# A change to a kernel

A Trainium2 kernel in raw Bass. Each change is traced through the code before it is run; then its result is given, and at the end why.

## The inputs

From the reference program:

~~~python
D_MODEL = 2048
BATCH = 1
SEQ = 256
DEPTH = 1
MLA_HEADS = 8
MLA_Q_RANK = 512
MLA_KV_RANK = 512
MLA_NOPE_DIM = 128
MLA_ROPE_DIM = 64
MLA_V_DIM = 128
FOX_HEADS = 8
FOX_HEAD_DIM = 128
D_FF = 5632
CONV_WIDTH = 3
Q_BLOCK = 128
ROPE_THETA = 10000.0
NORM_EPS = 1e-6
IN_SPLITS = (
    MLA_Q_RANK,
    MLA_KV_RANK,
    MLA_ROPE_DIM,
    FOX_HEADS * FOX_HEAD_DIM,
    FOX_HEADS * FOX_HEAD_DIM,
    FOX_HEADS * FOX_HEAD_DIM,
    FOX_HEADS,
    D_MODEL,
    D_MODEL,
)
D_IN = int(sum(IN_SPLITS))
SPLIT_IDX = [int(v) for v in np.cumsum(IN_SPLITS)[:-1]]
kernel_name = "hybrid_mla_fox_convffn_gated_merge"
_drawn_inputs = setup_inputs
def setup_inputs(seed: int = 0) -> dict:
    key = jax.random.key(seed)
    ks = jax.random.split(key, 20)
    def dense(k, shape, fan_in):
        return jax.random.normal(k, shape, jnp.float32) * fan_in ** -0.5
    def gain(k, n):
        return 1.0 + 0.02 * jax.random.normal(k, (DEPTH, n), jnp.float32)
    x = jax.random.normal(ks[0], (BATCH, SEQ, D_MODEL), jnp.float32)
    offset = jax.random.randint(ks[1], (BATCH, 1), 0, 4096)
    positions = (offset + jnp.arange(SEQ)[None, :]).astype(jnp.int32)
    return {
        "x": x,
        "positions": positions,
        "norm_mix": gain(ks[2], D_MODEL),
        "w_in": dense(ks[3], (DEPTH, D_MODEL, D_IN), D_MODEL),
        "b_forget": 3.0 + 0.5 * jax.random.normal(ks[4], (DEPTH, FOX_HEADS), jnp.float32),
        "norm_q_a": gain(ks[5], MLA_Q_RANK),
        "w_uq": dense(ks[6], (DEPTH, MLA_Q_RANK, MLA_HEADS * (MLA_NOPE_DIM + MLA_ROPE_DIM)), MLA_Q_RANK),
        "norm_kv_a": gain(ks[7], MLA_KV_RANK),
        "w_ukv": dense(ks[8], (DEPTH, MLA_KV_RANK, MLA_HEADS * (MLA_NOPE_DIM + MLA_V_DIM)), MLA_KV_RANK),
        "w_proj_mla": dense(ks[9], (DEPTH, MLA_HEADS * MLA_V_DIM, D_MODEL), MLA_HEADS * MLA_V_DIM),
        "w_proj_fox": dense(ks[10], (DEPTH, FOX_HEADS * FOX_HEAD_DIM, D_MODEL), FOX_HEADS * FOX_HEAD_DIM),
        "w_out": dense(ks[11], (DEPTH, D_MODEL, D_MODEL), D_MODEL),
        "norm_ffn": gain(ks[12], D_MODEL),
        "w_ffn_in": dense(ks[13], (DEPTH, D_MODEL, 2 * D_FF), D_MODEL),
        "w_conv": dense(ks[14], (DEPTH, CONV_WIDTH, 2 * D_FF), CONV_WIDTH),
        "b_conv": 0.02 * jax.random.normal(ks[15], (DEPTH, 2 * D_FF), jnp.float32),
        "w_ffn_out": dense(ks[16], (DEPTH, D_FF, D_MODEL), D_FF),
        "norm_final": 1.0 + 0.02 * jax.random.normal(ks[17], (D_MODEL,), jnp.float32),
    }
def setup_inputs(seed=0):
    import zlib
    import numpy as np
    out = dict(_drawn_inputs(seed))
    spreads = {}
    factors = {'norm_mix': 7.502,
     'norm_q_a': 8.0,
     'norm_kv_a': 8.0,
     'norm_ffn': 3.93,
     'b_conv': 3.925,
     'norm_final': 2.826}
    for name, (base, spread) in spreads.items():
        noise = np.random.default_rng([zlib.crc32(name.encode()), seed]).standard_normal(out[name].shape)
        drawn = base * np.exp(spread * noise) if base else spread * noise
        out[name] = __import__('jax').numpy.asarray(drawn.astype(out[name].dtype))
    for name, factor in factors.items():
        out[name] = (out[name] * factor).astype(out[name].dtype)
    return out
~~~

## The kernel

This version passes the check below. Parts that the changes do not touch are left out, as marked.

~~~python
import math
from contextlib import ExitStack
import numpy as np
import concourse.bass as bass
from concourse import mybir
from concourse.alu_op_type import AluOpType as ALU
P = 128
S = 256
D = 2048
NB = S // P
KD = D // P
RANK = 512
KR = RANK // P
H = 8
# ... lines 15 to 17 left out
FF = 5632
KF = FF // P
# ... lines 20 to 24 left out
COL_CQ, COL_CKV, COL_KROPE = 0, RANK, 2 * RANK
# ... lines 26 to 29 left out
RAW_SLOTS = 4
SPLIT_SLOTS = 4
CHUNK = 2048
PIECE = CHUNK // 2
SCORES = 3 * P
KIB = 1024
class Phase:
    def __init__(self, before, trips, widths, dmas=None):
        self.trips, self.widths, self.chunks = trips, widths, len(widths)
        dmas = dmas or [1] * self.chunks
        self.chunk0 = before.chunk0 + before.trips * before.chunks if before else 0
        self.offset = (before.offset + before.chunks) % RAW_SLOTS if before else 0
        base = before.landed_after if before else [0] * RAW_SLOTS
        self.per_body = [0] * RAW_SLOTS
        self.local = []
        for c in range(self.chunks):
            self.per_body[self.slot(c)] += 16 * dmas[c]
            self.local.append(base[self.slot(c)] + self.per_body[self.slot(c)])
        self.landed_after = [b + trips * n for b, n in zip(base, self.per_body)]
    def slot(self, c):
        return (self.offset + c) % RAW_SLOTS
    def landed(self, i, c):
        return i * self.per_body[self.slot(c)] + self.local[c]
    def piece(self, i, p):
        return i * (2 * self.chunks) + (2 * self.chunk0 + p + 1)
    def split_slot(self, p):
        return (2 * self.chunk0 + p) % SPLIT_SLOTS
    def freed(self, i, c):
        seam = self.chunks % RAW_SLOTS
        distance = seam if self.trips > 1 and seam and c < seam else RAW_SLOTS
        if isinstance(i, int) and 2 * (self.chunk0 + i * self.chunks + c - distance + 1) <= 0:
            return None
        return i * (2 * self.chunks) + 2 * (self.chunk0 + c - distance + 1)
MISC = ROPE + H
FOX_W, UKV_W, UQ_W, MISC_W = 2 * 3 * HD, 2 * 2 * HD, 2 * HD, KD // 2 * MISC
LATENT = Phase(None, 1, [PIECE] * 4 + [MISC_W] + [PIECE] * 4, [1] * 4 + [2] + [1] * 4)
PROJ0 = Phase(LATENT, 1, [PIECE] + [FOX_W] * 4 + [UKV_W, UQ_W], [KR] + [3] * 4 + [1, 1])
HEAD_CHUNKS, HEAD_DMAS = [PIECE] * 4 + [FOX_W] * 4 + [UKV_W, UQ_W], [1] * 4 + [3] * 4 + [1] * 2
HEAD_PIECES = 2 * len(HEAD_CHUNKS)
HEADS = Phase(PROJ0, (H - 2) // 2, HEAD_CHUNKS * 2, HEAD_DMAS * 2)
SEVENTH = Phase(HEADS, 1, HEAD_CHUNKS, HEAD_DMAS)
LAST = Phase(SEVENTH, 1, [PIECE] * 4)
MERGE = Phase(LAST, 4, [PIECE] * 4)
OUT = Phase(MERGE, 2, [PIECE] * 8)
FFN_IN = Phase(OUT, FF // 512, [PIECE] * 8, [2] * 8)
FFN_OUT = Phase(FFN_IN, 2, [PIECE] * 22)
READ_A = {MERGE: 1}
READ_B = {MERGE: 1 + H}
for _phase, _before in ((OUT, MERGE), (FFN_IN, OUT), (FFN_OUT, FFN_IN)):
    READ_A[_phase] = READ_A[_before] + _before.trips
# ... lines 80 to 86 stand in the diff
    def body(self, i, per_body, base=None):
        if base is not None:
            self.base = base
        self.i, self.per_body, self.n = i, per_body, 0
    def done(self, instruction):
        self.n += 1
        instruction.then_inc(self.sem, 1)
    def wait(self, back=0):
        self.engine.wait_ge(self.sem, self.i * self.per_body + (self.base + self.n - back))
# ... lines 96 to 98 left out
def hybrid_layer(nc, x, positions, norm_mix, w_in, b_forget, norm_q_a, w_uq, norm_kv_a, w_ukv, w_proj_mla,
                 w_proj_fox, w_out, norm_ffn, w_ffn_in, w_conv, b_conv, w_ffn_out, norm_final, y):
# ... lines 101 to 103 left out
    with ctx:
        base = 16512
        RAW_AT = base
        SPLIT_AT = RAW_AT + 32 * KIB
        XT_AT = SPLIT_AT + 32 * KIB
        BIG_AT = XT_AT + 32 * KIB
        RES_AT = BIG_AT + 88 * KIB
        SMALL_AT = RES_AT + 16 * KIB
        small = [SMALL_AT]
        def at(name, shape, offset, dtype=F32):
            return nc.alloc_sbuf_tensor_at(name, shape, dtype, offset=offset)
        def keep(name, shape, dtype=F32):
            t = at(name, shape, small[0], dtype)
            small[0] += -(-4 * int(np.prod(shape[1:])) // 32) * 32
            return t
        raw = [at(f"raw_{s}", [P, CHUNK], RAW_AT + s * 8 * KIB) for s in range(RAW_SLOTS)]
        w_hi = [at(f"w_hi_{s}", [P, PIECE], SPLIT_AT + s * 8 * KIB, F32R) for s in range(SPLIT_SLOTS)]
        w_lo = [at(f"w_lo_{s}", [P, PIECE], SPLIT_AT + s * 8 * KIB + 4 * KIB, F32R) for s in range(SPLIT_SLOTS)]
        xT_hi = at("xT_hi", [P, KD, S], XT_AT, F32R)
        xT_lo = at("xT_lo", [P, KD, S], XT_AT + 16 * KIB, F32R)
        gain_final = at("gain_final", [P, D], XT_AT)
        y_out = at("y_out", [P, NB, D], XT_AT + 8 * KIB)
        squares_y = at("squares_y", [P, 2, NB, 512], XT_AT + 24 * KIB)
        x_in = at("x_in", [P, NB, D], BIG_AT)
# ... lines 128 to 135 stand in the diff
        cT_hi = at("cT_hi", [P, 2, KR, S], BIG_AT + 32 * KIB, F32R)
        cT_lo = at("cT_lo", [P, 2, KR, S], BIG_AT + 40 * KIB, F32R)
        stage = [BIG_AT + 48 * KIB]
        def staged(name, shape, dtype=F32):
            t = at(name, shape, stage[0], dtype)
# ... lines 141 to 159 left out
        ident = at("ident", [P, P], BIG_AT + 87 * KIB + 512)
# ... lines 161 to 165 left out
        aT_hi = at("aT_hi", [P, KF, S], BIG_AT, F32R)
        aT_lo = at("aT_lo", [P, KF, S], BIG_AT + 44 * KIB, F32R)
        oT = at("oT", [P, 2, H, S], RES_AT)
        h = at("h", [P, NB, D], RES_AT)
        early = [RES_AT]
        def early_at(name, shape, dtype=F32):
            t = at(name, shape, early[0], dtype)
            early[0] += -(-4 * int(np.prod(shape[1:])) // 32) * 32
            return t
        upto = early_at("upto", [P, S])
        inv_freq = early_at("inv_freq", [P, HALF])
        pos_i = early_at("pos_i", [P, NB], I32)
        pos = early_at("pos", [P, NB])
        ang, turns, redu = (early_at(n, [P, 2, NB, HALF]) for n in ("ang", "turns", "redu"))
        bf = early_at("bf", [P, H])
        zf, zabs, zexp, zln, nlf = (early_at(n, [P, NB, H]) for n in ("zf", "zabs", "zexp", "zln", "nlf"))
        k_rot = early_at("k_rot", [P, NB, ROPE])
# ... lines 183 to 190 stand in the diff
        conv_now = keep("conv_now", [P, 2, 4, 2, 2])
        ss = keep("ss", [P, NB, 4])
        var, root, rstd, newt = (keep(n, [P, NB]) for n in ("var", "root", "rstd", "newt"))
# ... lines 194 to 196 left out
        q_rot_all = at("q_rot_all", [P, NB, H, ROPE], small[0])
        hidden = keep("hidden", [P, 2, 2, S])
        assert small[0] <= nc.sbuf_usable_end, small[0] - nc.sbuf_usable_end
        bank = ctx.enter_context(nc.psum_tensor("bank", [P, 8, 512], F32))
        th = bank[:, 4, :].rearrange("p (t s) -> p t s", s=S)
        def sem(name):
            return ctx.enter_context(nc.semaphore(name))
        def sems(*names):
            return [sem(n) for n in names]
        raw_landed = [sem(f"raw_landed_{s}") for s in range(RAW_SLOTS)]
# ... lines 207 to 217 stand in the diff
        nlf_ready, cumq_done, cumq_read, wide_ready, decay_done, decay_read = sems(
            "nlf_ready", "cumq_done", "cumq_read", "wide_ready", "decay_done", "decay_read")
        class Norm:
            def __init__(self, n):
                self.squared, self.varied, self.rooted, self.scaled, self.turned, self.hi, self.lo = sems(
                    *(f"{n}_{m}" for m in ("squared", "varied", "rooted", "scaled", "turned", "hi", "lo")))
        norm_x, norm_h, norm_cq, norm_ckv, norm_y = (Norm(n) for n in ("x", "h", "cq", "ckv", "y"))
        fox_hi, fox_lo, mla_hi, mla_lo, qrope_ready, qrot_ready, v_turned, bank5_hi, bank7_hi, bank5_lo, bank7_lo = \
            sems("fox_hi", "fox_lo", "mla_hi", "mla_lo", "qrope_ready", "qrot_ready", "v_turned", "bank5_hi",
                 "bank7_hi", "bank5_lo", "bank7_lo")
        misc_copied, misc_turned, diag_ready, wide_rstd, spread_ready = sems(
            "misc_copied", "misc_turned", "diag_ready", "wide_rstd", "spread_ready")
        q_products = sem("q_products")
        fox_by_token, gates_by_token, hidden_by_token = sems("fox_by_token", "gates_by_token", "hidden_by_token")
        scores_done, shifted, expd, normed, p_turned, p_hi, p_lo, o_done, o_read = (
            sems(f"{n}_fox", f"{n}_mla") for n in
            ("scores_done", "shifted", "expd", "normed", "p_turned", "p_hi", "p_lo", "o_done", "o_read"))
        o_split_hi, o_split, merged, m_hi, m_lo = sems("o_split_hi", "o_split", "merged", "m_hi", "m_lo")
        taps_on, first_tap, th_ready, act_ready, a_hi, a_lo = sems(
            "taps_on", "first_tap", "th_ready", "act_ready", "a_hi", "a_lo")
        last_product, last_added = sems("last_product", "last_added")
        y_ready = sems("y_ready_block_0", "y_ready_block_1_left", "y_ready_block_1_right")
# ... lines 240 to 242 left out
        w_in_v, w_uq_v, w_ukv_v, w_pm_v, w_pf_v, w_out_v, w_fi_v, w_fo_v = (
            tiled(w) for w in (w_in, w_uq, w_ukv, w_proj_mla, w_proj_fox, w_out, w_ffn_in, w_ffn_out))
        @block.sync
        def _(sp):
            def load(phase, i, c, *parts):
                slot, freed = phase.slot(c), phase.freed(i, c)
                if freed is not None:
                    sp.wait_ge(lo_done, freed)
                k, n = parts[0].shape[1:]
                wide = len(parts) * n
                rows = raw[slot][:, 0:k * wide].rearrange("p (k n) -> p k n", k=k)
                for t, part in enumerate(parts):
                    sp.dma_start(rows[:, :, t * n:(t + 1) * n], part).then_inc(raw_landed[slot], 16)
            def load_proj(phase, i, c0, j):
                if phase is PROJ0:
                    slot, of_heads = phase.slot(0), w_uq_v.rearrange("p k (h n) -> p k h n", h=H)
                    sp.wait_ge(lo_done, phase.freed(0, 0))
                    for k in range(KR):
                        sp.dma_start(raw[slot][:, k * H * ROPE:(k + 1) * H * ROPE].rearrange("p (h n) -> p h n", h=H),
                                     of_heads[:, k, :, HD:HD + ROPE]).then_inc(raw_landed[slot], 16)
                    c0 += 1
                for c in range(4):
                    load(phase, i, c0 + c, *(w_in_v[:, 4 * c:4 * c + 4, bass.ds(j * HD + (COL_FQ + t * H * HD), HD)]
                                             for t in range(3)))
                load(phase, i, c0 + 4, w_ukv_v[:, :, bass.ds(j * (2 * HD), 2 * HD)])
                load(phase, i, c0 + 5, w_uq_v[:, :, bass.ds(j * (HD + ROPE), HD)])
# ... lines 269 to 291 stand in the diff
            sp.wait_ge(lo_done, LATENT.freed(0, 4))
            misc = raw[LATENT.slot(4)][:, 0:2 * MISC_W].rearrange("p (k n) -> p k n", k=KD)
            for at0, col, n in ((0, COL_KROPE, ROPE), (ROPE, COL_F, H)):
                sp.dma_start(misc[:, :, at0:at0 + n], w_in_v[:, :, col:col + n]).then_inc(
                    raw_landed[LATENT.slot(4)], 16)
            for c in range(4):
                load(LATENT, 0, 5 + c, w_in_v[:, 4 * c:4 * c + 4, COL_CKV:COL_CKV + RANK])
            load_proj(PROJ0, 0, 0, 0)
            with sp.Fori(0, HEADS.trips) as i:
                for half in range(2):
                    c0 = half * len(HEAD_CHUNKS)
                    load_gate(HEADS, i, c0, i * 2 + half)
                    load_proj(HEADS, i, c0 + 4, i * 2 + (half + 1))
# ... lines 305 to 307 left out
            with sp.Fori(0, MERGE.trips) as i:
# ... lines 309 to 311 left out
            sp.wait_ge(o_read[1], H)
            sp.dma_start(x_again[:, :, :], x[0].rearrange("(b p) d -> p b d", p=P)).then_inc(x_again_landed, 16)
# ... lines 314 to 322 left out
            for i in range(FFN_OUT.trips):
                for c in range(22):
                    k0 = 4 * (c % 11)
                    load(FFN_OUT, i, c, w_fo_v[:, k0:k0 + 4, bass.ds(i * 1024 + c // 11 * 512, 512)])
                    if i == 0 and c == 8:
                        sp.wait_ge(piece_used, FFN_IN.piece(FFN_IN.trips - 1, 15))
                        sp.dma_start(gain_final[:, :], norm_final.partition_broadcast(P)).then_inc(gain_landed, 16)
            sp.wait_ge(y_ready[0], 1)
            sp.dma_start(y[0, 0:P, :], y_out[:, 0, :]).then_inc(y_landed, 16)
            for half in range(2):
                cols = slice(half * (D // 2), (half + 1) * (D // 2))
                sp.wait_ge(y_ready[1 + half], 1)
                sp.dma_start(y[0, P:S, cols], y_out[:, 1, cols]).then_inc(y_landed, 16)
            sp.wait_ge(y_landed, 3 * 16)
# ... lines 337 to 341 left out
        def _(pool):
            nc.gpsimd.memset(ident[:, :], 0.0).then_inc(pool_chain, 1)
            nc.gpsimd.memset(upto[:, :], 1.0).then_inc(pool_chain, 1)
# ... lines 345 to 347 left out
            nc.gpsimd.affine_select(out=ident[:, :], in_=ident[:, :], compare_op=ALU.not_equal, fill=1.0, base=0,
                                    pattern=[[-1, P]], channel_multiplier=1).then_inc(tables_built, 1)
            nc.gpsimd.affine_select(out=upto[:, 0:P], in_=upto[:, 0:P], compare_op=ALU.is_ge, fill=0.0, base=0,
                                    pattern=[[1, P]], channel_multiplier=-1).then_inc(tables_built, 1)
            for diagonal in (0, 2 * P):
                block_of = mask[:, diagonal:diagonal + P]
                nc.gpsimd.affine_select(out=block_of, in_=block_of, compare_op=ALU.is_ge, fill=MASKED, base=0,
                                        pattern=[[-1, P]], channel_multiplier=1).then_inc(tables_built, 1)
# ... lines 356 to 361 stand in the diff
        def tiles_of(first, tiles):
            return bank[:, first:first + 2, :].rearrange("p b (t s) -> p (b t) s", s=S)[:, 0:tiles, :]
        def spread_bank(k):
# ... lines 365 to 367 left out
        def latent_bank(first):
            return lambda k: bank[:, first + k // 2, k % 2 * S:k % 2 * S + S]
        @block.scalar
# ... lines 371 to 377 stand in the diff
                nc.scalar.activation(w_hi[s][:, 0:n], raw[phase.slot(c)][:, p % 2 * n:p % 2 * n + n],
                                     ACT.Copy).then_inc(hi_done, 1)
            def turned_hi(norm, source, gain, out, tiles, at_once=False):
                for k in tiles:
                    act.wait_ge(norm.turned, KR if at_once else k + 1)
                    nc.scalar.activation(out(k), source(k), ACT.Copy,
                                         scale=gain_T[:, gain + k:gain + k + 1]).then_inc(norm.hi, 1)
            def take_root(norm, blocks=slice(0, NB), n=1):
# ... lines 386 to 388 left out
            def warm_up(function):
                warmed.append(function)
                nc.scalar.activation(spare[:, len(warmed) - 1:len(warmed)], ident[:, 0:1], function)
# ... lines 392 to 394 left out
            def latent_squares(norm, first, done):
                act.wait_ge(piece_used, done)
                for b in range(NB):
                    nc.scalar.activation(junk[:, b * RANK:(b + 1) * RANK], bank[:, first + b, :], ACT.Square,
# ... lines 399 to 424 stand in the diff
            latent_squares(norm_cq, 2, LATENT.piece(0, 7))
            take_root(norm_cq)
            for p in range(12, 14):
                split_hi(LATENT, 0, p)
            act.wait_ge(piece_used, LATENT.piece(0, 9))
            nc.scalar.activation(misc_T[:, :], bank[0:MISC, 4, 0:S], ACT.Copy).then_inc(misc_copied, 1)
            spread_rstd(5, 1)
            for p in range(14, 16):
                split_hi(LATENT, 0, p)
            turned_hi(norm_cq, latent_bank(6), 2 * KD, lambda k: cT_hi[:, 0, k, :], range(KR), at_once=True)
# ... lines 435 to 438 left out
            for p in range(16, 18):
                split_hi(LATENT, 0, p)
# ... lines 441 to 519 left out
            def merged_hi(n):
                act.wait_ge(merged, n)
                panel = bass.ds((n - 1) * 4, 4)
                nc.scalar.activation(mT_hi[:, panel, :], gates[:, bass.ds((n - 1) * 4 + KD, 4), :], ACT.Copy, scale=0.5).then_inc(m_hi, 1)
# ... lines 524 to 530 left out
            def residual_squares(norm, pair, read, panel):
                squares = squares_h if norm is norm_h else squares_y
                act.wait_ge(pair_read[pair], read)
                for b in range(NB):
                    last = nc.scalar.activation(squares[:, pair, b, :],
                                                h[:, b, panel * 512:panel * 512 + 512], ACT.Square,
                                                accum_out=ss[:, b, panel:panel + 1])
                last.then_inc(norm.squared, 1)
# ... lines 539 to 612 left out
            for b in range(NB):
                act.wait_ge(last_added, b + 1)
                nc.scalar.activation(squares_y[:, 1, b, :], h[:, b, D - 512:D], ACT.Square,
                                     accum_out=ss[:, b, 3:4]).then_inc(norm_y.squared, 1)
# ... lines 617 to 621 left out
        def _(dve):
            chain = Chain(dve, dve_chain)
            def split_lo(phase, i, p):
                c, n, s = p // 2, phase.widths[p // 2], phase.split_slot(p)
                dve.wait_ge(hi_done, phase.piece(i, p))
                nc.vector.tensor_tensor(w_lo[s][:, 0:n], raw[phase.slot(c)][:, p % 2 * n:p % 2 * n + n],
                                        w_hi[s][:, 0:n].bitcast(F32), ALU.subtract).then_inc(lo_done, 1)
            def reciprocal_root(norm, squares, panels, width, out=rstd, ready=None, within=None, blocks=slice(0, NB),
                                n=1):
                dve.wait_ge(norm.squared, squares)
# ... lines 632 to 659 left out
            def by_token(tiles, count, ready):
                nc.vector.tensor_tensor(tiles, tiles, rstd_wide[:, :].unsqueeze(1).to_broadcast([P, count, S]),
                                        ALU.mult).then_inc(ready, 1)
            def turned_lo(norm, source, gain, hi, lo, tiles, at_once=False):
                for k in tiles:
                    dve.wait_ge(norm.hi, KR if at_once else k + 1)
                    nc.vector.scalar_tensor_tensor(out=lo(k), in0=source(k), scalar=gain_T[:, gain + k:gain + k + 1],
                                                   in1=hi(k).bitcast(F32), op0=ALU.mult,
                                                   op1=ALU.subtract).then_inc(norm.lo, 1)
            def rotary_products(b, source, heads, scale=None):
                pairs = source.rearrange("p (t f) -> p t f", f=HALF)
                for table, product in ((cos_t, rot_a), (sin_t, rot_b)):
                    out = product[:, b, 0:heads * ROPE].rearrange("p (t f) -> p t f", f=HALF)
                    factor = table[:, b, :].unsqueeze(1).to_broadcast([P, 2 * heads, HALF])
                    if scale is None:
                        last = nc.vector.tensor_tensor(out, pairs, factor, ALU.mult)
                    else:
# ... lines 677 to 689 stand in the diff
            chain.link(nc.vector.tensor_copy(pos[:, :], pos_i[:, :]))
            for b in range(NB):
                for t in range(2):
# ... lines 693 to 702 left out
            for bits in (5, 13, 21, None):
                part = rest if bits is None else math.floor(rest * 2.0 ** bits) / 2.0 ** bits
# ... lines 705 to 708 left out
                    in1=source[:, :, :, :].rearrange("p a b f -> p (a b f)"), op0=ALU.mult, op1=ALU.add))
                source = redu
            chain.link(nc.vector.tensor_scalar(redu[:, 1, :, :], redu[:, 1, :, :], math.pi / 2, None, ALU.add))
# ... lines 712 to 725 stand in the diff
                split_lo(LATENT, 0, p)
            reciprocal_root(norm_cq, NB, 1, RANK, within=rstd_x)
            for b in range(NB):
                last = nc.vector.tensor_scalar(cq_n[:, b, :], bank[:, 2 + b, :], rstd[:, b:b + 1], None, ALU.mult)
            last.then_inc(pair_read[1], 1)
            for p in range(12, 16):
                split_lo(LATENT, 0, p)
            turned_lo(norm_cq, latent_bank(6), 2 * KD, lambda k: cT_hi[:, 0, k, :], lambda k: cT_lo[:, 0, k, :],
                      range(KR), at_once=True)
            dve.wait_ge(misc_turned, 1)
            dve.wait_ge(bf_landed, 16)
            dve.wait_ge(tables_ready, 1)
            def misc_of(b, cols):
                return bank[:, 5, b * MISC + cols.start:b * MISC + cols.stop]
            for b in range(NB):
                last = nc.vector.scalar_tensor_tensor(out=zf[:, b, :], in0=misc_of(b, slice(ROPE, MISC)),
# ... lines 742 to 746 left out
            for b in range(NB):
                last = rotary_products(b, misc_of(b, slice(0, ROPE)), 1, rstd_x)
# ... lines 749 to 753 left out
            split_lo(LATENT, 0, 16)
            split_lo(LATENT, 0, 17)
            dve.wait_ge(f_exp, 2)
            nc.vector.tensor_tensor(nlf[:, :, :], nlf[:, :, :], zln[:, :, :], ALU.add).then_inc(nlf_ready, 1)
            for p in range(2):
                split_lo(PROJ0, 0, p)
            dve.wait_ge(kr_hi_ready, 1)
            nc.vector.tensor_tensor(kr_lo[:, :], bank[0:ROPE, 6, 0:S], kr_hi[:, :].bitcast(F32),
                                    ALU.subtract).then_inc(kr_ready, 1)
            split_lo(PROJ0, 0, 2)
# ... lines 764 to 783 stand in the diff
                                                       ALU.mult)
# ... lines 785 to 793 stand in the diff
                return nc.vector.tensor_tensor(lo[:, :, :].rearrange("p a b -> p (a b)"), source,
                                               hi[:, :, :].rearrange("p a b -> p (a b)").bitcast(F32), ALU.subtract)
            def stage_fox_lo(n):
# ... lines 797 to 910 left out
            def add_residual(pair, done, source, panel):
                dve.wait_ge(piece_used, done)
                cols = slice(panel * 512, panel * 512 + 512)
# ... lines 914 to 924 left out
            for i in range(OUT.trips):
                for p in range(16):
                    if i == 0 and p == 4:
                        merge_panel(MERGE.trips, MERGE.piece(MERGE.trips - 1, 7), lambda: split_lo(OUT, 0, 4))
                        dve.wait_ge(x_again_landed, 16)
# ... lines 930 to 951 left out
            def hidden_panel(i, b, n, between):
                chain.body(n - 1, PANEL_STEPS, before_ffn)
                nc.vector.tensor_copy(conv_now[:, b, :, :, :],
                                      conv_T[:, :, :, bass.ds((n - 1) * 2, 2)]).then_inc(taps_on, 1)
# ... lines 956 to 976 left out
                tiles = bass.ds((n - 1) * 2, 2)
# ... lines 978 to 994 left out
            def gain_panel(panel, blocks=range(NB)):
# ... lines 996 to 999 left out
                cols = slice(panel * 512, panel * 512 + 512)
# ... lines 1001 to 1003 left out
            for i in range(FFN_OUT.trips):
# ... lines 1005 to 1009 left out
                else:
# ... lines 1011 to 1013 left out
                    dve.wait_ge(gain_landed, 16)
# ... lines 1015 to 1023 left out
            for b in range(NB):
# ... lines 1025 to 1031 left out
                cols = slice(0, D // 2 if b else D)
# ... lines 1033 to 1035 left out
        def _(pe):
# ... lines 1037 to 1057 left out
            def moving_tiles(phase, p, k0, wide, outs, xk, k_last):
                def run():
                    for kk in range(2):
                        k = k0 + kk
                        for b in range(NB):
                            hi, lo = xk(k)
                            last = product(outs(b), (hi[:, b * P:(b + 1) * P], lo[:, b * P:(b + 1) * P]),
                                           weights(phase, p, kk * wide, wide), k == 0, k == k_last)
                    return last
                return run
            def xk(k):
                return xT_hi[:, k, :], xT_lo[:, k, :]
            def turn(norm, source, target, tiles):
                for k in tiles:
                    if k >= 4:
                        pe.wait_ge(norm.lo, k - 3)
                    for b in range(NB):
                        last = nc.tensor.transpose(target(k)[:, b * P:(b + 1) * P], source[:, b, k * P:(k + 1) * P],
# ... lines 1076 to 1101 stand in the diff
                    last = nc.tensor.matmul(bank[:, b, t * P:(t + 1) * P], ones[:, :], diag[:, t, :], start=True,
                                            stop=True)
                last.then_inc(wide_rstd, 1)
            for p in range(8, 10):
                def run():
                    for kk in range(8):
                        k = 8 * (p - 8) + kk
                        last = product(bank[0:MISC, 4, 0:S], weights(LATENT, p, kk * MISC, MISC), xk(k), k == 0,
                                       k == KD - 1)
                    return last
                piece(LATENT, 0, p, run)
            pe.wait_ge(tables_built, 5)
            spread(x_diag, 5, 1)
            pe.wait_ge(taps_read, 1)
            for p in range(10, 18):
                piece(LATENT, 0, p, moving_tiles(LATENT, p, 2 * (p - 10), RANK, lambda b: bank[:, b, :], xk, KD - 1))
# ... lines 1118 to 1126 left out
                if p == 15:
                    pe.wait_ge(norm_cq.lo, KR)
# ... lines 1129 to 1132 left out
                if p == 16:
                    pe.wait_ge(nlf_ready, 1)
# ... lines 1135 to 1138 left out
            def project_fox(phase, i, p0, after=lambda p: None):
                for q in range(8):
                    piece(phase, i, p0 + q, still_tiles(phase, p0 + q, 2 * q, 3, 3 * HD,
                                                        lambda t: bank[:, 4 + t // 2, t % 2 * S:t % 2 * S + S], xk, KD - 1))
                    after(q)
            def latent(which):
                return lambda k: (cT_hi[:, which, k, :], cT_lo[:, which, k, :])
            def project_mla(phase, i, p0):
                for q in range(2):
                    def run():
                        for kk in range(2):
                            k = 2 * q + kk
                            product(bank[:, 6, 0:S], weights(phase, p0 + q, kk * 2 * HD, HD), latent(1)(k), k == 0,
                                    k == KR - 1)
                            last = product(bank[:, 7, 0:S], weights(phase, p0 + q, kk * 2 * HD + HD, HD), latent(1)(k),
                                           k == 0, k == KR - 1)
                        return last
                    piece(phase, i, p0 + q, run)
                for q in range(2):
                    def run():
                        for kk in range(2):
                            k = 2 * q + kk
                            last = product(bank[:, 6, S:2 * S], weights(phase, p0 + 2 + q, kk * HD, HD), latent(0)(k),
                                           False, k == KR - 1)
                        return last
                    piece(phase, i, p0 + 2 + q, run)
            def decay_of(head):
                pe.wait_ge(wide_ready, head + 1)
                if head >= 2:
                    pe.wait_ge(decay_read, head - 1)
# ... lines 1169 to 1176 stand in the diff
                    turn(norm_ckv, ckv_n, latent_bank(0), range(KR))
# ... lines 1178 to 1184 stand in the diff
            project_mla(PROJ0, 0, 10)
            def scores(branch, n, qk_hi, qk_lo, rotary, q_at=0):
                for b in range(NB):
                    out = bank[:, 4 + 2 * branch, b * P:b * P + (b + 1) * P]
                    qs, ks = slice(b * P, (b + 1) * P), slice(0, (b + 1) * P)
# ... lines 1190 to 1194 left out
            def turn_probabilities(branch, n):
                pe.wait_ge(normed[branch], n)
                for blk in range(3):
                    last = nc.tensor.transpose(bank[:, 5 + 2 * branch, blk * P:(blk + 1) * P],
                                               prob[branch][:, blk * P:(blk + 1) * P], ident[:, :])
# ... lines 1200 to 1206 left out
            def one_head(phase, i, n, first):
                pe.wait_ge(pair_read[1], n)
                for p in range(8):
                    piece(phase, i, first + p, still_tiles(phase, first + p, 2 * p, 4, 4 * P,
                                                   lambda t: bank[:, 2 + t // 2, t % 2 * S:t % 2 * S + S], xk, KD - 1))
                    if p == 1:
# ... lines 1213 to 1216 left out
                        for b in range(NB):
                            cols = slice(b * P, (b + 1) * P)
# ... lines 1219 to 1327 left out
~~~

## The check

Each version is built for the chip and then run in the instruction-level simulator with its race detector on. The run must end, and the outputs must be finite and agree with the reference within bounds. A version can fail by a data race, a semaphore race, a deadlock, NaN or inf, wrong values, a read of memory that it has not written, or a refusal by the build. The simulator fills memory that was never written with NaN and refuses most reads of bytes that still belong to an earlier tile.

## Change 1, to the kernel above

~~~diff
--- before.py
+++ after.py
@@ -80,7 +80,7 @@
     READ_B[_phase] = READ_B[_before] + _before.trips
 O_GROUPS = ((1, slice(0, 4)), (1, slice(4, H - 1)), (1, slice(H - 1, H)), (0, slice(0, 4)), (0, slice(4, H)))
 GROUPS_READ = (1, 1, 2, 3, 4, 4, 5, 5)
-TILES_AT = {4: (8, 10), 5: (10, 12), 6: (12, 14), 7: (14, 16)}
+TILES_AT = {1: (4, 6), 3: (6, 8), 6: (8, 10), 7: (10, 12), 8: (12, 14), 9: (14, 16)}
 class Chain:
     def __init__(self, engine, sem):
         self.engine, self.sem, self.base, self.i, self.n, self.per_body = engine, sem, 0, 0, 0, 0
@@ -128,8 +128,10 @@
         ckv_n = at("ckv_n", [P, NB, RANK], BIG_AT)
         junk = at("junk", [P, D], BIG_AT + 16 * KIB)
         conv_rows = at("conv_rows", [2 * KF, 4, P], BIG_AT + 24 * KIB)
-        gain_rows = at("gain_rows", [2 * KD + 2 * KR, P], BIG_AT + 26 * KIB)
+        mix_rows = at("mix_rows", [KD, P], BIG_AT + 26 * KIB)
+        gain_rows = at("gain_rows", [KD + 2 * KR, P], BIG_AT + 26 * KIB + 512)
         cq_n = at("cq_n", [P, NB, RANK], BIG_AT + 27 * KIB)
+        x_diag = at("x_diag", [P, NB, P], BIG_AT + 31 * KIB)
         gates = at("gates", [P, 2 * KD, S], BIG_AT)
         mT_hi = at("mT_hi", [P, KD, S], BIG_AT, F32R)
         mT_lo = at("mT_lo", [P, KD, S], BIG_AT + 16 * KIB, F32R)
@@ -183,8 +185,7 @@
         cos_t, sin_t = (early_at(n, [P, NB, HALF]) for n in ("cos_t", "sin_t"))
         misc_T = early_at("misc_T", [MISC, S])
         rot_a, rot_b = (early_at(f"rot_{n}", [P, NB, H * ROPE]) for n in ("a", "b"))
-        nlf_wide = early_at("nlf_wide", [P, NB, P])
-        x_diag = early_at("x_diag", [P, NB, P])
+        nlf_wide = early_at("nlf_wide", [P, 2, NB, P])
         assert early[0] <= SMALL_AT
         gain_T = keep("gain_T", [P, 2 * KD + 2 * KR])
         conv_T = keep("conv_T", [P, 4, 2, KF])
@@ -207,11 +208,12 @@
         hi_done, lo_done, piece_used = sems("hi_done", "lo_done", "piece_used")
         pair_read = sems("pair_a_read", "pair_b_read")
         dve_chain, pool_chain = sems("dve_chain", "pool_chain")
-        x_landed = sems("x_landed_0", "x_landed_1")
-        gains_landed, taps_landed, pos_landed, bf_landed, x_again_landed, gain_landed, y_landed = sems(
-            "gains_landed", "taps_landed", "pos_landed", "bf_landed", "x_again_landed", "gain_landed", "y_landed")
-        tables_built, gains_turned, gains_read, taps_turned, taps_read = sems(
-            "tables_built", "gains_turned", "gains_read", "taps_turned", "taps_read")
+        first_landed = sem("first_landed")
+        x_landed = sems(*(f"x_landed_{q}" for q in range(4)))
+        mix_landed, taps_landed, pos_landed, bf_landed, x_again_landed, gain_landed, y_landed = sems(
+            "mix_landed", "taps_landed", "pos_landed", "bf_landed", "x_again_landed", "gain_landed", "y_landed")
+        tables_built, mix_turned, mix_read, taps_turned, taps_read = sems(
+            "tables_built", "mix_turned", "mix_read", "taps_turned", "taps_read")
         angles_ready, tables_ready, f_abs, f_exp, misc_read, krot_ready, kr_turned, kr_hi_ready, kr_ready = sems(
             "angles_ready", "tables_ready", "f_abs", "f_exp", "misc_read", "krot_ready", "kr_turned", "kr_hi_ready",
             "kr_ready")
@@ -269,23 +271,28 @@
             def load_gate(phase, i, c0, j):
                 for c in range(4):
                     load(phase, i, c0 + c, w_in_v[:, 4 * c:4 * c + 4, bass.ds(j * 512 + COL_GATE, 512)])
-            for half in range(2):
-                cols = slice(half * (D // 2), (half + 1) * (D // 2))
-                sp.dma_start(x_in[:, :, cols], x[0].rearrange("(b p) d -> p b d", p=P)[:, :, cols]).then_inc(
-                    x_landed[half], 16)
-                if half == 0:
-                    row = 0
-                    for vec, n in ((norm_mix, KD), (norm_ffn, KD), (norm_q_a, KR), (norm_kv_a, KR)):
-                        sp.dma_start(gain_rows[row:row + n, :], vec[0].rearrange("(t p) -> t p", p=P)).then_inc(
-                            gains_landed, 16)
-                        row += n
-                for c in (2 * half, 2 * half + 1):
-                    load(LATENT, 0, c, w_in_v[:, 4 * c:4 * c + 4, COL_CQ:COL_CQ + RANK])
-                if half == 0:
+            x_blocks = x[0].rearrange("(b p) d -> p b d", p=P)
+            sp.dma_start(mix_rows[:, :], norm_mix[0].rearrange("(t p) -> t p", p=P)).then_inc(mix_landed, 16)
+            for quarter in range(4):
+                cols = slice(quarter * 512, quarter * 512 + 512)
+                sp.dma_start(x_in[:, :, cols], x_blocks[:, :, cols]).then_inc(x_landed[quarter], 16)
+                if quarter == 0:
+                    for p in range(2):
+                        sp.dma_start(raw[0][:, p * PIECE:(p + 1) * PIECE].rearrange("p (k n) -> p k n", k=2),
+                                     w_in_v[:, 2 * p:2 * p + 2, COL_CQ:COL_CQ + RANK]).then_inc(
+                                         (first_landed, raw_landed[0])[p], 16)
                     for b in range(NB):
                         sp.dma_start(pos_i[:, b:b + 1], positions[0, b * P:(b + 1) * P].unsqueeze(1)).then_inc(
                             pos_landed, 16)
+                else:
+                    load(LATENT, 0, quarter, w_in_v[:, 4 * quarter:4 * quarter + 4, COL_CQ:COL_CQ + RANK])
+                if quarter == 2:
                     sp.dma_start(bf[:, :], b_forget[0].partition_broadcast(P)).then_inc(bf_landed, 16)
+                    row = 0
+                    for vec, n in ((norm_ffn, KD), (norm_q_a, KR), (norm_kv_a, KR)):
+                        sp.dma_start(gain_rows[row:row + n, :], vec[0].rearrange("(t p) -> t p", p=P)).then_inc(
+                            taps_landed, 16)
+                        row += n
                     sp.dma_start(conv_rows[:, 0:3, :], w_conv[0].rearrange("a (t p) -> t a p", p=P)).then_inc(
                         taps_landed, 16)
                     sp.dma_start(conv_rows[:, 3, :], b_conv[0].rearrange("(t p) -> t p", p=P)).then_inc(taps_landed, 16)
@@ -356,6 +363,12 @@
             for f in range(HALF):
                 last = nc.gpsimd.memset(inv_freq[:, f:f + 1], float(np.float32(THETA ** (-2.0 * f / ROPE))))
             last.then_inc(tables_built, 1)
+            pool.wait_ge(nlf_ready, 1)
+            for head in range(H):
+                if head >= 2:
+                    pool.wait_ge(decay_done, head - 1)
+                nc.gpsimd.tensor_copy(nlf_wide[:, head % 2, :, :],
+                                      nlf[:, :, head:head + 1].to_broadcast([P, NB, P])).then_inc(wide_ready, 1)
             for b in range(NB):
                 pool.wait_ge(q_products, b + 1)
                 rotary_sums(nc.gpsimd, q_rot_all[:, b, :, :], b, H).then_inc(qrope_ready, 1)
@@ -371,7 +384,9 @@
         def _(act):
             def split_hi(phase, i, p):
                 c, n, s = p // 2, phase.widths[p // 2], phase.split_slot(p)
-                if p % 2 == 0:
+                if phase is LATENT and c == 0:
+                    act.wait_ge((first_landed, raw_landed[0])[p], 16)
+                elif p % 2 == 0:
                     act.wait_ge(raw_landed[phase.slot(c)], phase.landed(i, c))
                 if phase is not LATENT or p >= SPLIT_SLOTS:
                     act.wait_ge(piece_used, phase.piece(i, p - SPLIT_SLOTS))
@@ -399,26 +414,22 @@
                                          accum_out=ss[:, b, 0:1]).then_inc(norm.squared, 1)
             act.wait_ge(tables_built, 1)
             warm_up(ACT.Copy)
-            act.wait_ge(gains_read, 1)
-            for half in range(2):
-                turned_hi(norm_x, spread_bank, 0, lambda k: xT_hi[:, k, :], range(4 * half, 4 * half + 4))
-                split_hi(LATENT, 0, half)
-            for p in range(2, 4):
+            act.wait_ge(mix_read, 1)
+            turned_hi(norm_x, spread_bank, 0, lambda k: xT_hi[:, k, :], range(4))
+            for p in range(10):
                 split_hi(LATENT, 0, p)
-            for p in range(4, 8):
-                split_hi(LATENT, 0, p)
-                turned_hi(norm_x, spread_bank, 0, lambda k: xT_hi[:, k, :], range(*TILES_AT[p]))
+                if p in TILES_AT:
+                    turned_hi(norm_x, spread_bank, 0, lambda k: xT_hi[:, k, :], range(*TILES_AT[p]))
                 if p == 5:
                     act.wait_ge(angles_ready, 1)
                     nc.scalar.activation(sin_t[:, :, :], redu[:, 0, :, :], ACT.Sin)
                     nc.scalar.activation(cos_t[:, :, :], redu[:, 1, :, :], ACT.Sin).then_inc(tables_ready, 1)
-            for b in range(NB):
-                split_hi(LATENT, 0, 8 + b)
-                act.wait_ge(x_landed[1], 16)
-                if b:
-                    act.wait_ge(norm_x.squared, b)
-                nc.scalar.activation(junk[:, :], x_in[:, b, :], ACT.Square,
-                                     accum_out=ss[:, b, 0:1]).then_inc(norm_x.squared, 1)
+                if p >= 8:
+                    b = p - 8
+                    if b:
+                        act.wait_ge(norm_x.squared, b)
+                    nc.scalar.activation(junk[:, :], x_in[:, b, :], ACT.Square,
+                                         accum_out=ss[:, b, 0:1]).then_inc(norm_x.squared, 1)
             take_root(norm_x)
             for p in range(10, 12):
                 split_hi(LATENT, 0, p)
@@ -677,13 +688,11 @@
                         last = nc.vector.scalar_tensor_tensor(out=out, in0=pairs, scalar=scale[:, b:b + 1], in1=factor,
                                                               op0=ALU.mult, op1=ALU.mult)
                 return last
-            dve.wait_ge(gains_turned, 1)
-            nc.vector.tensor_copy(gain_T[:, :], bank[:, 1, 0:2 * KD + 2 * KR]).then_inc(gains_read, 1)
+            dve.wait_ge(mix_turned, 1)
+            nc.vector.tensor_copy(gain_T[:, 0:KD], bank[:, 1, 0:KD]).then_inc(mix_read, 1)
             x_tiles = (norm_x, spread_bank, 0, lambda k: xT_hi[:, k, :], lambda k: xT_lo[:, k, :])
-            for half in range(2):
-                turned_lo(*x_tiles, range(4 * half, 4 * half + 4))
-                split_lo(LATENT, 0, half)
-            for p in range(2, 4):
+            turned_lo(*x_tiles, range(4))
+            for p in range(2):
                 split_lo(LATENT, 0, p)
             dve.wait_ge(pos_landed, 16 * NB)
             dve.wait_ge(tables_built, 5)
@@ -712,14 +721,16 @@
             limit = 3.1415925
             nc.vector.tensor_scalar(redu[:, :, :, :], redu[:, :, :, :], limit, -limit, ALU.min,
                                     ALU.max).then_inc(angles_ready, 1)
-            for p in range(4, 8):
+            turned_lo(*x_tiles, range(*TILES_AT[1]))
+            for p in range(2, 10):
                 split_lo(LATENT, 0, p)
-                turned_lo(*x_tiles, range(*TILES_AT[p]))
-            dve.wait_ge(taps_turned, 1)
-            nc.vector.tensor_copy(conv_T[:, :, :, :].rearrange("p a h t -> p (a h t)"),
-                                  bank[:, 1, 0:8 * KF]).then_inc(taps_read, 1)
-            for p in range(8, 10):
-                split_lo(LATENT, 0, p)
+                if p in TILES_AT:
+                    turned_lo(*x_tiles, range(*TILES_AT[p]))
+                if p == 7:
+                    dve.wait_ge(taps_turned, 1)
+                    nc.vector.tensor_copy(conv_T[:, :, :, :].rearrange("p a h t -> p (a h t)"), bank[:, 1, 0:8 * KF])
+                    nc.vector.tensor_copy(gain_T[:, KD:2 * KD + 2 * KR],
+                                          bank[:, 1, 8 * KF:8 * KF + KD + 2 * KR]).then_inc(taps_read, 1)
             reciprocal_root(norm_x, NB, 1, D, out=rstd_x)
             diagonal(rstd_x, x_diag)
             for p in range(10, 12):
@@ -764,20 +775,13 @@
             dve.wait_ge(cumq_done, 1)
             nc.vector.tensor_scalar(cum_q[:, :, :].rearrange("p b h -> p (b h)"), bank[:, 7, 0:NB * H], -1.0, None,
                                     ALU.mult).then_inc(cumq_read, 1)
-            def widen(head):
-                nc.vector.tensor_copy(nlf_wide[:, :, :],
-                                      nlf[:, :, head:head + 1].to_broadcast([P, NB, P])).then_inc(wide_ready, 1)
-            widen(0)
-            split_lo(PROJ0, 0, 3)
-            for p in range(4, 6):
+            for p in range(3, 5):
                 split_lo(PROJ0, 0, p)
             for head in range(H):
-                split_lo(PROJ0, 0, 6 + head)
+                split_lo(PROJ0, 0, 5 + head)
                 dve.wait_ge(decay_done, head + 1)
-                if head + 1 < H:
-                    widen(head + 1)
                 nc.vector.tensor_copy(decay[:, head, :], bank[:, 6 + head % 2, 0:S]).then_inc(decay_read, 1)
-                if head == 1:
+                if head == 2:
                     reciprocal_root(norm_ckv, NB, 1, RANK, within=rstd_x)
                     for b in range(NB):
                         last = nc.vector.tensor_scalar(ckv_n[:, b, :], bank[:, b, :], rstd[:, b:b + 1], None,
@@ -785,9 +789,10 @@
                     last.then_inc(pair_read[0], 1)
                 if head in (3, 4):
                     rotary_products(head - 3, bank[:, 2 + head - 3, :], H).then_inc(q_products, 1)
-                if head == 5:
+                if head == 6:
                     turned_lo(norm_ckv, latent_bank(0), 2 * KD + KR, lambda k: cT_hi[:, 1, k, :],
                               lambda k: cT_lo[:, 1, k, :], range(KR), at_once=True)
+            split_lo(PROJ0, 0, 13)
             dve.wait_ge(qrope_ready, NB)
             dve.wait_ge(spread_ready, 1)
             def lo_of(hi, lo, source):
@@ -1076,26 +1081,26 @@
                                                    ident[:, :])
                     last.then_inc(norm.turned, 1)
             pe.wait_ge(tables_built, 1)
-            pe.wait_ge(x_landed[0], 16)
-            turn(norm_x, x_in, spread_bank, range(4))
-            pe.wait_ge(gains_landed, 4 * 16)
-            n_rows = 2 * KD + 2 * KR
-            nc.tensor.transpose(bank[:, 1, 0:n_rows], gain_rows[:, :], ident[0:n_rows, 0:n_rows]).then_inc(
-                gains_turned, 1)
-            turn(norm_x, x_in, spread_bank, range(4, 8))
+            pe.wait_ge(mix_landed, 16)
+            nc.tensor.transpose(bank[:, 1, 0:KD], mix_rows[:, :], ident[0:KD, 0:KD]).then_inc(mix_turned, 1)
+            def turn_x(tiles):
+                pe.wait_ge(x_landed[tiles[0] // 4], 16)
+                turn(norm_x, x_in, spread_bank, tiles)
+            turn_x(range(4))
             for p in range(8):
                 pe.wait_ge(norm_x.lo, 2 * p + 2)
                 piece(LATENT, 0, p, moving_tiles(LATENT, p, 2 * p, RANK, lambda b: bank[:, 2 + b, :], xk, KD - 1))
-                if p + 3 in TILES_AT:
-                    pe.wait_ge(x_landed[1], 16)
-                    turn(norm_x, x_in, spread_bank, range(*TILES_AT[p + 3]))
-                if p == 3:
-                    pe.wait_ge(gains_read, 1)
-                    pe.wait_ge(taps_landed, 2 * 16)
+                if 2 * p + 4 < KD:
+                    turn_x(range(2 * p + 4, 2 * p + 6))
+                if p == 4:
+                    pe.wait_ge(mix_read, 1)
+                    pe.wait_ge(taps_landed, 5 * 16)
                     for a in range(4):
-                        last = nc.tensor.transpose(bank[:, 1, a * 2 * KF:(a + 1) * 2 * KF], conv_rows[:, a, :],
-                                                   ident[0:2 * KF, 0:2 * KF])
-                    last.then_inc(taps_turned, 1)
+                        nc.tensor.transpose(bank[:, 1, a * 2 * KF:(a + 1) * 2 * KF], conv_rows[:, a, :],
+                                            ident[0:2 * KF, 0:2 * KF])
+                    n_rows = KD + 2 * KR
+                    nc.tensor.transpose(bank[:, 1, 8 * KF:8 * KF + n_rows], gain_rows[:, :],
+                                        ident[0:n_rows, 0:n_rows]).then_inc(taps_turned, 1)
             def spread(diag, b, n):
                 pe.wait_ge(diag_ready, n)
                 for t in range(NB):
@@ -1169,8 +1174,9 @@
                 else:
                     pe.wait_ge((kr_ready, cumq_read)[head], 1)
                 out = bank[:, 6 + head % 2, 0:S]
-                nc.tensor.matmul(out, nlf_wide[:, 0, :], upto[:, :], start=True, stop=False)
-                nc.tensor.matmul(out[:, P:S], nlf_wide[:, 1, :], upto[:, 0:P], start=False,
+                wide = nlf_wide[:, head % 2]
+                nc.tensor.matmul(out, wide[:, 0, :], upto[:, :], start=True, stop=False)
+                nc.tensor.matmul(out[:, P:S], wide[:, 1, :], upto[:, 0:P], start=False,
                                  stop=True).then_inc(decay_done, 1)
                 if head == 5:
                     pe.wait_ge(pair_read[0], 1)
@@ -1178,7 +1184,8 @@
             for p in range(2):
                 piece(PROJ0, 0, p, moving_tiles(PROJ0, p, 2 * p, H * ROPE, lambda b: bank[:, 2 + b, :], latent(0), KR - 1))
             pe.wait_ge(misc_read, 1)
-            project_fox(PROJ0, 0, 2, decay_of)
+            decay_of(0)
+            project_fox(PROJ0, 0, 2, lambda q: decay_of(q + 1) if q + 1 < H else None)
             pe.wait_ge(q_products, NB)
             pe.wait_ge(norm_ckv.lo, KR)
             pe.wait_ge(decay_read, H)
~~~

### Trace

1. Hunks in order.
- `TILES_AT` is rekeyed to pieces 1, 3, 6, 7, 8, 9.
- `gain_rows` is split into `mix_rows` and a 24-row `gain_rows`; `x_diag` moves to BIG_AT+31 KiB; `nlf_wide` gains a second buffer.
- `first_landed`, four `x_landed`, `mix_*` semaphores replace `gains_*`.
- SP: x in quarters, chunk 0 as two DMAs, gain rows counted on `taps_landed`.
- Pool: widening of `nlf` for eight heads, moved from DVE.
- ACT: new wait for chunk 0, reordered splits and tiles, `x_landed[1]` wait removed before the squares.
- DVE: gain copy in two parts, reordered splits, decay loop shifted by one piece.
- PE: mix transpose, `turn_x`, taps and gains at p == 4, `decay_of(0)` before the fox pieces.

2. Space. `x_in` takes 0–16 KiB of BIG, `junk` 16–24, `conv_rows` 24–26. `mix_rows` takes 26 to 26.5, `gain_rows` 26.5 to 27, `cq_n` 27–31, `x_diag` 2·128·4 = 1024 bytes at 31–32. `cT_hi` starts at 32. The early area is unchanged in total: 1 KiB + 1 KiB became 2 KiB. `gates` covers 31–32 KiB, but only its last tile does, and it belongs to the heads, long after `spread(x_diag, 5, 1)`. The old place of `x_diag` under `oT` ruled out a late use too. No overlap in time appears.

3. Chunk 0. The DMAs fill columns 0:1024 and 1024:2048 of `raw[0]` from k rows 0–1 and 2–3, the same layout as one k=4 load. `raw_landed[0]` gets 16, and `split_hi` p=1 waits for 16; p=0 waits `first_landed` 16. For chunk 4 `landed` is 16+32 = 48, and the increments are 16+2·16 = 48. Could a misc DMA satisfy p=1's wait? It is issued after `lo_done` ≥ 2, which needs piece 1 split already. The counts agree.

4. Is the gain data complete? `taps_landed` receives three gain DMAs and two conv DMAs: 5·16, as PE waits. Gain order ffn 16, q 4, kv 4 lands in `gain_T` columns 16, 32, 36, matching `2 * KD` and `2 * KD + KR`. Bank 1 use: 8·44 = 352, plus 24 = 376 ≤ 512 columns. `mix_read` precedes the overwrite of columns 0:16.

5. Could `spread_bank`, whose body is left out, lie in bank 1? The old code transposed 352 columns there at p == 3 while tiles 10–13 could be in flight, covering all four rotating positions. Any 256-column tile in that bank would have been overwritten, so bank 1 holds no tile.

6. Readers of the later `gain_T` columns. ACT's `turned_hi(norm_cq, ...)` waits `norm.turned`; PE's cq turn lies after `pe.wait_ge(taps_read, 1)` (the turn itself is in left-out lines of the later loop, but `norm_cq.lo` at p == 15 places it there). DVE then waits `norm.hi`. The first copy, of `conv_T`, has no increment; the next copy carries `taps_read`. The Trainium skill's VectorE page says that the next operation starts only after the pipe empties, and its PSUM page calls that queue strict FIFO, so bank 1 has been read by then. First tiles: ACT waits `mix_read`, DVE waits ACT's `norm.hi`.

7. Latent loop by hand. PE turns 0–3, p0 (lo ≥ 2), turns 4,5; p1 (lo ≥ 4), 6,7; p2 (lo ≥ 6), 8,9; p3 (lo ≥ 8), 10,11; p4 (lo ≥ 10), 12,13, taps; p5 (lo ≥ 12), 14,15; p6, p7 (lo ≥ 14, 16).
ACT: tiles 0–3, split 0, split 1, tiles 4,5, splits 2 and 3, tiles 6,7, splits 4–6, tiles 8,9, and so on. Split 6 needs `piece_used` 3, i.e. p2, whose lo ≥ 6 comes from DVE's `turned_lo` before `split_lo` 2. Split 7 needs p3, lo ≥ 8, given at DVE p=3. Split 8 needs p4, lo ≥ 10, given at p=6. Split 9 needs p5, lo ≥ 12, given at p=7 before DVE's taps wait. Every wait points backward.

8. Does DVE's `taps_turned` wait at p == 7 close a cycle? PE reaches those transposes after p4 and turns 12, 13, which need lo ≥ 9 and 10; tiles 8 and 9 are done at DVE p=6. `angles_ready` at ACT p == 5 is produced before DVE's tiles 4,5, and needs only positions and Pool tables. No cycle.

9. Removed `x_landed[1]` wait. The square of block 0 follows `turned_hi` on tiles 12, 13, which waits `norm.turned` 14. PE passed `x_landed[3]` before turning 12, and quarters 0–2 earlier. All of `x_in` is therefore ordered before ACT's read. `junk` is rewritten only after `norm_x.squared` 1.

10. Pool widening. Head h writes buffer h%2; from head 2 it waits `decay_done` ≥ h−1, so PE has finished head h−2, the last reader. PE waits `wide_ready` h+1. Pool reads `nlf` after `nlf_ready`; both operands are SBUF, legal for GpSimd. Could head 1's increment meet head 0's wait? Each Q7 core works in FIFO order and completion needs all eight, so head 0 finishes first. `nlf_wide[:, head % 2]` is a partial index giving [P, NB, P], which `wide[:, 0, :]` suits.

11. Decay loop. PE: `decay_of(0)`, piece 2, `decay_of(1)`, … piece 8, `decay_of(7)`, piece 9. DVE at head h has split through 5+h. `split_hi` 5+h needs piece 1+h used, and PE runs that just before `decay_of(h)`. h=0: pieces 0, 1, `kr_ready` (already signalled). h=4: piece 5, then `decay_read` ≥ 3, present. h=7: split 12 needs piece 8; `decay_read` ≥ 6 present; `wide_ready` 8 needs `decay_done` 6. Split 13 needs piece 9, which follows `decay_of(7)`. All fourteen pieces are split once.

12. ckv work: head 2 after split 7, formerly head 1 after split 7; head 6 after split 11, formerly head 5 after split 11. So ACT's left-out order meets the same split sequence. PE's ckv turn in `decay_of(5)` now follows piece 6 and needs `pair_read[0]` from head 2. Rotary products come one piece earlier, after pieces 0 and 1 were proven done by `decay_done`. Pool's rotary sums follow its widening, whose last wait is `decay_done` 6; DVE waits `qrope_ready` only afterwards.

13. Banks: decay alternates 6 and 7 under `decay_read`; head 0 waits `kr_ready`, head 1 `cumq_read`. Fox tiles use banks 4 and 5 after `misc_read`. No pair is unordered.

14. No fault was found. The riskiest access is ACT's unguarded square of `x_in`, closed by `act.wait_ge(norm.turned, ...)` behind `pe.wait_ge(x_landed[tiles[0] // 4], 16)`. Next is the double-buffered `nlf_wide`, closed by `pool.wait_ge(decay_done, head - 1)`. The residual doubt rests on left-out ACT and PE lines. The forecast is a pass.

Verdict before the run: it passes the check (chance of passing: 85 in 100).

### Result

The version passed the check.

## Why change 1 passed

A near version failed with a semaphore race:

~~~text
SemaphoreRace: Activation (I-911) waits for semaphore $100 raw_landed_0 >= 16, which can be met by SP (I-158) (incremented it to 16) and also by SP (I-159) (incremented it to 32): on hardware the wait may pass after either.
~~~

From that version to this one:

~~~diff
--- before.py
+++ after.py
@@ -63,5 +63,5 @@
 MISC = ROPE + H
 FOX_W, UKV_W, UQ_W, MISC_W = 2 * 3 * HD, 2 * 2 * HD, 2 * HD, KD // 2 * MISC
-LATENT = Phase(None, 1, [PIECE] * 4 + [MISC_W] + [PIECE] * 4, [2] + [1] * 3 + [2] + [1] * 4)
+LATENT = Phase(None, 1, [PIECE] * 4 + [MISC_W] + [PIECE] * 4, [1] * 4 + [2] + [1] * 4)
 PROJ0 = Phase(LATENT, 1, [PIECE] + [FOX_W] * 4 + [UKV_W, UQ_W], [KR] + [3] * 4 + [1, 1])
 HEAD_CHUNKS, HEAD_DMAS = [PIECE] * 4 + [FOX_W] * 4 + [UKV_W, UQ_W], [1] * 4 + [3] * 4 + [1] * 2
@@ -209,4 +209,5 @@
         pair_read = sems("pair_a_read", "pair_b_read")
         dve_chain, pool_chain = sems("dve_chain", "pool_chain")
+        first_landed = sem("first_landed")
         x_landed = sems(*(f"x_landed_{q}" for q in range(4)))
         mix_landed, taps_landed, pos_landed, bf_landed, x_again_landed, gain_landed, y_landed = sems(
@@ -279,5 +280,6 @@
                     for p in range(2):
                         sp.dma_start(raw[0][:, p * PIECE:(p + 1) * PIECE].rearrange("p (k n) -> p k n", k=2),
-                                     w_in_v[:, 2 * p:2 * p + 2, COL_CQ:COL_CQ + RANK]).then_inc(raw_landed[0], 16)
+                                     w_in_v[:, 2 * p:2 * p + 2, COL_CQ:COL_CQ + RANK]).then_inc(
+                                         (first_landed, raw_landed[0])[p], 16)
                     for b in range(NB):
                         sp.dma_start(pos_i[:, b:b + 1], positions[0, b * P:(b + 1) * P].unsqueeze(1)).then_inc(
@@ -384,5 +386,5 @@
                 c, n, s = p // 2, phase.widths[p // 2], phase.split_slot(p)
                 if phase is LATENT and c == 0:
-                    act.wait_ge(raw_landed[0], 16 * (p + 1))
+                    act.wait_ge((first_landed, raw_landed[0])[p], 16)
                 elif p % 2 == 0:
                     act.wait_ge(raw_landed[phase.slot(c)], phase.landed(i, c))
~~~

Chunk 0 of `LATENT` arrives as two DMAs that are both in flight with nothing between them, and `split_hi` waits for each half separately. `(first_landed, raw_landed[0])[p], 16)` gives each half its own semaphore, and `act.wait_ge((first_landed, raw_landed[0])[p], 16)` waits on the matching one.

In the near version both halves did `.then_inc(raw_landed[0], 16)` and `split_hi` waited `16 * (p + 1)`. The message reports the p = 0 wait, `raw_landed_0 >= 16`, as one that either I-158 or I-159 can meet. Those are the two half loads: they are the first two increments of `raw_landed[0]`, and the `misc` DMAs could only raise it to 48 and 64. Issue order on SP does not fix which lands first. The Trainium skill's DMA page adds that two in-flight DMAs sharing a semaphore can fill each other's count, and asks for one semaphore per slot in flight. The message and that page together decide the case.

In the passing version `raw_landed[0]` has one increment, to 16, before the p = 1 wait. The two `misc` DMAs come after `sp.wait_ge(lo_done, LATENT.freed(0, 4))`, which is 2 and so requires piece 1 to be split. With `[1] * 4 + [2] + [1] * 4`, chunk 4 waits 16 + 32 = 48, which matches the increments. The near count would be 32 + 32 = 64.

The trace in hindsight. The forecast was right. Step 3 decided it: one increment of 16 per semaphore, misc loads held behind `lo_done` 2, then 48. It asked only about misc DMAs and did not say why the halves need separate semaphores. Step 14 ranked the `x_in` square riskiest instead.

Step 6 is false in "the next operation starts only after the pipe empties": the VectorE page qualifies this with "A next op that is not held starts earlier", and warns that DRAIN is no data fence.

Step 5 infers the four-tile rotation, step 6 places the cq turn in left-out lines, and steps 12 and 13 rest partly on unseen ACT and PE lines. The pass settles those doubts for the simulator only; the chip was not run.

To carry over. When one load is split into two DMAs whose halves are awaited separately, check that each in-flight DMA has its own semaphore, and recount every later threshold on the old one.
